# A change to a kernel

A Trainium2 kernel in raw Bass. Each change is traced through the code before it is run; then its result is given, and at the end why.

## The inputs

From the reference program:

~~~python
D_MODEL = 1024
BATCH = 1
SEQ = 1024
DEPTH = 1
DEC_BATCH = 8
DEC_SEQ = 8
PAST_LEN = 8192
PAGE_SIZE = 128
MIX_WIDTH = D_MODEL
C_CONV = MIX_WIDTH // 2
C_RWKV = MIX_WIDTH - C_CONV
HEAD_DIM = 64
N_HEADS = C_RWKV // HEAD_DIM
CONV_WIDTH = 31
D_DECAY_LORA = 64
D_AAA_LORA = 64
D_GATE_LORA = 128
D_SHIFT = 3 * C_RWKV + D_DECAY_LORA + D_AAA_LORA + D_GATE_LORA
D_IN = 2 * C_CONV + D_SHIFT
N_EXPERT_GROUPS = 4
EXPERTS_PER_GROUP = 8
TOP_K = 2
D_EXPERT = 256
RMS_EPS = 1e-6
LN_EPS = 1e-5
GN_EPS = 64e-5
RWKV_SPLITS = (C_RWKV, 2 * C_RWKV, 3 * C_RWKV, 3 * C_RWKV + D_DECAY_LORA,
               3 * C_RWKV + D_DECAY_LORA + D_AAA_LORA)
kernel_name = "hymba_conformer_rwkv7_hiermoe_step"
~~~

The reference program's inputs, by name, type and shape:

~~~text
x_prompt: float32 [1, 1024, 1024]
x_sample: float32 [8, 8, 1024]
state_conv: float32 [1, 8, 30, 512]
state_shift: float32 [1, 8, 1792]
state_wkv: float32 [1, 8, 8, 64, 64]
norm1_g: float32 [1, 1024]
w_in: float32 [1, 1024, 2816]
conv_w: float32 [1, 31, 512]
conv_b: float32 [1, 512]
conv_ln_g: float32 [1, 512]
conv_ln_b: float32 [1, 512]
mu_shift: float32 [1, 1792]
w0: float32 [1, 512]
w_decay_up: float32 [1, 64, 512]
a0: float32 [1, 512]
w_aaa_up: float32 [1, 64, 512]
w_gate_up: float32 [1, 128, 512]
k_k: float32 [1, 512]
k_a: float32 [1, 512]
r_k: float32 [1, 512]
gn_g: float32 [1, 512]
gn_b: float32 [1, 512]
w_out: float32 [1, 1024, 1024]
norm2_g: float32 [1, 1024]
w_router_group: float32 [1, 1024, 4]
b_router_group: float32 [1, 4]
w_router_expert: float32 [1, 1024, 32]
b_router_expert: float32 [1, 32]
w_exp_gate: float32 [1, 4, 8, 1024, 256]
w_exp_up: float32 [1, 4, 8, 1024, 256]
w_exp_down: float32 [1, 4, 8, 256, 1024]
norm_f_g: float32 [1024]
~~~

## The kernel

This version passes the check below. Parts that the changes do not touch are left out, as marked.

~~~python
from contextlib import ExitStack
import numpy as np
import concourse.bass as bass
from concourse import mybir
F32 = mybir.dt.float32
U32 = mybir.dt.uint32
F16 = mybir.dt.float16
ALU = mybir.AluOpType
ACT = mybir.ActivationFunctionType
AX = mybir.AxisListType
P = 128
D = 1024
# ... lines 13 to 16 left out
N = SEQ + NS
NT = SEQ // P + 1
C = 512
# ... lines 20 to 24 left out
ZT = DS // P
# ... lines 26 to 58 left out
def hybrid_decoder_step(nc, x_prompt, x_sample, state_conv, state_shift, state_wkv, norm1_g, w_in, conv_w, conv_b,
# ... lines 60 to 64 left out
    with ctx:
# ... lines 66 to 88 left out
        before = chmean
# ... lines 90 to 96 left out
        w0_all, w_da, w_g = (late[:, k * C:(k + 1) * C] for k in range(3))
# ... lines 98 to 109 left out
        O_ZS = 0
# ... lines 111 to 116 left out
        O_EX = O_CO + CT * N
        zs = at(O_ZS, ZT, N)
# ... lines 119 to 134 left out
        ps = ctx.enter_context(nc.psum_tensor("ps", [P, 8, 512], F32))
# ... lines 136 to 140 left out
        w_aa = at(O_EX + N, C)
# ... lines 142 to 145 left out
        PIECES = [(n0, min(n0 + C, N)) for n0 in range(0, N, C)]
# ... lines 147 to 149 left out
        R0, K0, V0, WA0, GL0 = 0, 4, 8, 12, 13
# ... lines 151 to 159 left out
        lw = take(C)
# ... lines 161 to 176 left out
        rk8 = lw.rearrange("p (h n) -> p h n", h=CT)
# ... lines 178 to 237 left out
        w_rt = w_da[:, 0:DC * (NG + NE)].rearrange("p (c n) -> p c n", c=DC)
        b_rt = w0_all[:, 0:NG + NE]
# ... lines 240 to 302 left out
        assert O_W >= O_XN and O_W + RW * WSZ <= O_CO
        off[0] = O_W + RW * WSZ
        wgu.append(take(2, DC, F))
        wd = take(2, D)
        hT = take(2, P)
        g_idx = [sb(f"g_idx{s}", [P, 1], U32) for s in range(2)]
        s_idx = [sb(f"s_idx{s}", [P, 1], U32) for s in range(2)]
        yk = [at(O_XN + i * TOPK * D, TOPK, D) for i in range(NT)]
        fin = [v[:, 0, :] for v in yk]
        fin_sq = [v[:, 1, :] for v in yk]
        s_last = sb("s_last", [P, 1], U32)
        def banks(b, n=1):
            return ps[:, b:b + n, :].rearrange("p b n -> p (b n)")
        const_ready = sem("const_ready")
        pool_chain = sem("pool_chain")
        dve_chain = sem("dve_chain")
        tables_in = sem("tables_in")
        tables_psum = sem("tables_psum")
        tables_done = sem("tables_done")
        gain1_in = sem("gain1_in")
        x_loaded = [sem(f"x_loaded{s}") for s in range(3)]
        sq_done, std_done, xn_done, eps_ready = sem("sq_done"), sem("std_done"), sem("xn_done"), sem("eps_ready")
        rms_eps, gn_eps = stat[:, 7, 4:5], stat[:, 7, 5:6]
        xT_psum, xT_act, xT_dve = sem("xT_psum"), sem("xT_act"), sem("xT_dve")
        w_loaded = [sem(f"w_loaded{s}") for s in range(6)]
        proj_done = sem("proj_done")
        sig_done = sem("sig_done")
        z_ready = sem("z_ready")
        zs_done, last_done, hx_ready, conv_tap = sem("zs_done"), sem("last_done"), sem("hx_ready"), sem("conv_tap")
        tail_psum, tail_copied = sem("tail_psum"), sem("tail_copied")
        tanh_done = sem("tanh_done")
        decay_psum, decay_sum, decay_done, lw_done = (sem(n) for n in ("decay_psum", "decay_sum", "decay_done", "lw_done"))
        iclr_psum, iclr_done, ksq_done = sem("iclr_psum"), sem("iclr_done"), sem("ksq_done")
        knorm_part, knorm_root, knorm_done = sem("knorm_part"), sem("knorm_root"), sem("knorm_done")
        rnb_done, kback_psum, kk_done, gl_tanh, gl_done = (sem(n) for n in ("rnb_done", "kback_psum", "kk_done", "gl_tanh",
                                                                            "gl_done"))
        tails_out = sem("tails_out")
        cmean_psum, cdev_done, csq_done, cvar_part = (sem(n) for n in ("cmean_psum", "cdev_done", "csq_done",
                                                                       "cvar_part"))
        cvar_done, cstd_done, csum_done = sem("cvar_done"), sem("cstd_done"), sem("csum_done")
        ln_step, ln_sig, ln_done = sem("ln_step"), sem("ln_sig"), sem("ln_done")
        c_psum, e_done, prod_done, prod2_done = sem("c_psum"), sem("e_done"), sem("prod_done"), sem("prod2_done")
        ar_done = sem("ar_done")
        tok_psum, tok_done = sem("tok_psum"), sem("tok_done")
        gb_psum, gk_psum, gb_done, gk_done, pt_done = (sem(n) for n in (
            "gb_psum", "gk_psum", "gb_done", "gk_done", "pt_done"))
        yl_psum, mm_done, xx_psum, x_done = (sem(n) for n in ("yl_psum", "mm_done", "xx_psum", "x_done"))
        u_out, u_in, blk_done, inv_out, inv_in = (sem(n) for n in ("u_out", "u_in", "blk_done", "inv_out", "inv_in"))
        rhs_psum, rhs_done, u_psum, u_done = (sem(n) for n in ("rhs_psum", "rhs_done", "u_psum", "u_done"))
        s_psum, s_sum, s_done, y_psum, y_done = (sem(n) for n in ("s_psum", "s_sum", "s_done", "y_psum", "y_done"))
        def conv_tile(i, r):
            return co[:, :, i * P:i * P + r]
        def conv_sig(i, r):
            return (yT[:, i + 1, :, :] if i < NT - 2 else kb)[:, :, 0:r]
        def tokens_of(i):
            return P if i < NT - 1 else NS
        def chunks_of(i):
# ... lines 360 to 365 stand in the diff
        s_loaded, s8_psum, s8_in = sem("s_loaded"), sem("s8_psum"), sem("s8_in")
        a8_done, uv8_done, s8_done = sem("a8_done"), sem("uv8_done"), sem("s8_done")
        gdev_done, gsq_done, gvar_done, gstd_done, grstd_done = (sem(n) for n in (
            "gdev_done", "gsq_done", "gvar_done", "gstd_done", "grstd_done"))
        yn_done, tr_psum, aff_done, yadd_done = sem("yn_done"), sem("tr_psum"), sem("aff_done"), sem("yadd_done")
        rk_done, rk_psum, rk_used = sem("rk_done"), sem("rk_psum"), sem("rk_used")
        gate_psum, mix_done = sem("gate_psum"), sem("mix_done")
        inv8_psum = sem("inv8_psum")
        def tokens_rows(i):
            return ytok[i % 2] if i < NT - 1 else y8
        def groups(v, i):
            n = 4 * chunks_of(i)
            return v.rearrange("p c h n -> p (c h) n")[:, 0:n, :]
        def logit_bank(i):
            return 7 if i == NT - 2 else 6
        def var_bank(p):
            return 7 if p else 6
        def proj_bank(q):
            return 3 * (q % 2) if q < MT - 1 else 5
        def proj_parts(q):
            b = proj_bank(q)
            return ps[:, b:b + 2, 0:PW], ps[:, b + 2, 0:S0], ps[:, b + 2, S0:S0 + NS]
        def halves(v):
            return v.rearrange("p (b n) -> p b n", b=2)
        def rk_of(i):
            return rkp if i < NT - 1 else rk8
        tables2_in = sem("tables2_in")
        o_psum, h_done, xn2_done = sem("o_psum"), sem("h_done"), sem("xn2_done")
        xn2_stored = [sem(f"xn2_stored{s}") for s in range(2)]
        lg_psum, lg_done = sem("lg_psum"), sem("lg_done")
        g_rows = sb("g_rows", [P, NGR], U32)
        s_rows = sb("s_rows", [P, NGR], U32)
        unit_slot = sb("unit_slot", [1, NUP], U32)
        unit_need = sb("unit_need", [1, NUP], U32)
        expert_ends = sb("expert_ends", [1, NE], U32)
        expert_ids = sb("expert_ids", [1, NE], U32)
        last_turn = sb("last_turn", [1, 1], U32)
        w_k = shift0[:, :, :].rearrange("p t b -> p (t b)")[:, 0:TOPK * NT].rearrange("p (k i) -> p k i", k=TOPK)
        turns_ready = sem("turns_ready")
        iota_done, softmax_in, softmax_done = sem("iota_done"), sem("softmax_in"), sem("softmax_done")
        cum_done, rank_psum, onehot_done, onehot_used, idx_done = (sem(n) for n in (
            "cum_done", "rank_psum", "onehot_done", "onehot_used", "idx_done"))
        wgu_in = w_loaded[0:RW]
        wgu_0 = [16 * len(range(s, MT, 6)) for s in range(RW)]
        rows_ready = sem("rows_ready")
        wd_in = [w_loaded[5], *x_loaded]
        wd_0 = [16 * len(range(5, MT, 6))] + [16 + 16 * (NT // 3)] * 3
        gu_here, wd_here, gu_copied, down_copied = (sem(n) for n in ("gu_here", "wd_here", "gu_copied", "down_copied"))
        xg_zero = sem("xg_zero")
        pool_past_waits = sem("pool_past_waits")
        gi_ready, si_ready = sem("gi_ready"), sem("si_ready")
        xg_in = [sem(f"xg_in{s}") for s in range(2)]
        ye_out = [sem(f"ye_out{s}") for s in range(2)]
        gu_psum, gs_done, gmul_done, hx_done, ht_psum, ht_done = (sem(n) for n in (
            "gu_psum", "gs_done", "gmul_done", "hx_done", "ht_psum", "ht_done"))
        yd_psum, ye_act, ye_dve = sem("yd_psum"), sem("ye_act"), sem("ye_dve")
        yk_in = [*w_loaded, *x_loaded]
# ... lines 423 to 445 left out
        def _(sp):
# ... lines 447 to 468 left out
            sp.dma_start(w0_all[:, :], w0[0, :].partition_broadcast(P)).then_inc(tables_in, 16)
            sp.dma_start(w_da[0:64, :], w_decay_up[0]).then_inc(tables_in, 16)
            sp.dma_start(w_aa[64:128, :], w_aaa_up[0]).then_inc(tables_in, 16)
# ... lines 472 to 519 left out
            sp.wait_ge(decay_sum, NT)
# ... lines 521 to 644 left out
            for n in range(NT):
                result_out(n)
            sp.wait_ge(fin_out[0], 16 + 16 * ((NT + 1) // 2))
            sp.wait_ge(fin_out[1], 16 + 16 * (NT // 2))
            sp.wait_ge(fin_stored, 16 + 32 * (CT + 1))
            sp.wait_ge(tails_out, 16 * 13)
        N_TABLES = 18
        @block.gpsimd
        def _(pool):
            step = [0]
            def link(ins):
                step[0] += 1
                ins.then_inc(pool_chain, 1)
                pool.wait_ge(pool_chain, step[0])
            def select(v, cmp, base, cm, pattern, fill=0.0):
                link(pool.affine_select(out=v, in_=v, compare_op=cmp, fill=fill, base=base, pattern=pattern,
                                        channel_multiplier=cm))
            link(pool.memset(ident[:, :], 0.0))
            select(ident[:, :], ALU.not_equal, 0, 1, [[-1, P]], 1.0)
            pool.sem_inc(const_ready, 1)
            link(pool.memset(tri_cum[:, :, :, :], LOGW))
            select(tri_cum[:, 0, :, :], ALU.is_ge, 0, -1, [[64, 2], [1, 64]])
            select(tri_cum[:, 1, :, :], ALU.is_ge, -1, -1, [[64, 2], [1, 64]])
            for e in range(2):
                select(tri_cum[:, e, :, :], ALU.is_ge, 0, 1, [[-64, 2], [0, 64]])
            link(pool.memset(tri_cum8[:, :, :], LOGW))
            select(tri_cum8[:, 0, :], ALU.is_ge, 0, -1, [[1, 64]])
            select(tri_cum8[:, 1, :], ALU.is_ge, -1, -1, [[1, 64]])
            for e in range(2):
                select(tri_cum8[:, e, :], ALU.is_ge, 0, 1, [[-ST, SB], [0, ST]])
            link(pool.memset(mask_ar[0:64, :, :], 1.0))
            select(mask_ar[0:64, 0, :], ALU.is_ge, -1, -1, [[1, 64]])
            select(mask_ar[0:64, 1, :], ALU.is_ge, 0, -1, [[1, 64]])
            link(pool.memset(mask_ar8[0:64, :, :], 1.0))
            select(mask_ar8[0:64, 0, :], ALU.is_ge, -1, -1, [[1, 64]])
            select(mask_ar8[0:64, 1, :], ALU.is_ge, 0, -1, [[1, 64]])
            for e in range(2):
                select(mask_ar8[0:64, e, :], ALU.is_ge, 0, 1, [[-ST, SB], [0, ST]])
            link(pool.memset(mask_lv[0:64, :, :], 1.0))
            for k in range(4, LV):
                m = 1 << k
                v = mask_lv[0:64, k - 4, :]
                select(v, ALU.is_ge, -m, 1, [[-2 * m, 32 // m], [0, 2 * m]])
                select(v, ALU.is_ge, 2 * m - 1, -1, [[2 * m, 32 // m], [0, 2 * m]])
                select(v, ALU.is_ge, m - 1, 0, [[0, 32 // m], [-1, 2 * m]])
                select(v, ALU.not_equal, 0, 1, [[-1, 64]], 1.0)
            link(pool.memset(rowmask[0:64, :], 1.0))
            select(rowmask[0:64, :], ALU.is_ge, 0, 1, [[-ST, SB]])
            select(rowmask[0:64, :], ALU.is_ge, ST - 1, -1, [[ST, SB]])
            link(pool.memset(seqmask[:, :, :], 1.0))
            select(seqmask[:, :, :], ALU.is_ge, 0, 0, [[-ST, SB], [1, 64]])
            select(seqmask[:, :, :], ALU.is_ge, ST - 1, 0, [[ST, SB], [-1, 64]])
            for m, v in ((headsum, 1.0), (headmean, 1.0 / HD)):
                link(pool.memset(m[:, :], 0.0))
                link(pool.memset(m[0:64, 0:64], v))
                link(pool.memset(m[64:128, 64:128], v))
            link(pool.memset(head_sel[:, :, :], 0.0))
# ... lines 702 to 709 stand in the diff
            link(pool.memset(chmean[:, :], 1.0 / C))
            pool.memset(ones[:, :], 1.0).then_inc(const_ready, 1)
            def scaled_r_k(j):
                r = tokens_of(j)
                t = slice(j * P, j * P + r)
                pool.wait_ge(e_done, 3 * j + 1)
                if j >= 3:
                    pool.wait_ge(y_psum, 2 * (j - 2))
                pool.tensor_tensor(AR[j % 3][:, :, 1, 0:r], zs[:, R0:R0 + CT, t], e_in[:, :, 0:r], ALU.mult)\
                    .then_inc(ar_done, 1)
                if r == P:
                    pool.tensor_copy(e_last[j % 3], e_in.rearrange("p h (c n) -> p h c n", c=2)[:, :, :, 63])
                pool.wait_ge(kk_done, 2 * j + 2)
                link(pool.tensor_tensor(zs[:, K0:K0 + CT, t], zs[:, K0:K0 + CT, t], th[:, :, 0:r], ALU.mult))
                pool.wait_ge(e_done, 3 * j + 2)
                if j >= 1:
                    pool.wait_ge(tok_psum, 3 * j)
                    pool.wait_ge(gk_psum, j)
                else:
                    pool.wait_ge(zs_done, ZT - 1)
                pool.tensor_tensor(kt[:, :, 0:r], zs[:, K0:K0 + CT, t], e_neg[:, :, 0:r], ALU.mult)\
                    .then_inc(prod2_done, 1)
            for j in range(ZT):
                q = NCONV + j
                zt = ORDER[q] - 8
                if j == ZT - 1:
                    scaled_r_k(0)
                zb = zbuf[j % 2] if j < ZT - 1 else z_last
                pool.wait_ge(z_ready, j + 1)
                pool.tensor_copy(lastz[:, zt, 0:1], zb[:, SEQ:SEQ + 1])
                pool.tensor_copy(lastz[:, zt, 1:1 + SB], zb[:, 1 + SEQ:].rearrange(
                    "p (b t) -> p b t", b=SB)[:, :, ST]).then_inc(last_done, 1)
            pool.wait_ge(gain1_in, 32)
            pool.wait_ge(tables_in, 16 * (N_TABLES + 3))
            pool.wait_ge(tails_out, 16 * 5)
            pool.memset(SS[0], 0.0).then_inc(s_done, 1)
            def r_times_k(i):
                r = tokens_of(i)
                t = slice(i * P, i * P + r)
                pool.wait_ge(prod2_done, i + 1)
                if 1 <= i < NT - 1:
                    pool.wait_ge(rk_psum, i)
                pool.tensor_tensor(rk_of(i)[:, :, 0:r], zs[:, R0:R0 + CT, t], zs[:, K0:K0 + CT, t], ALU.mult)\
                    .then_inc(rk_done, 1)
            def y_scaled(i):
                y = groups(tokens_rows(i), i)
                pool.wait_ge(grstd_done, i + 1)
                pool.tensor_tensor(y, y, gvar[:, 0:y.shape[1]].unsqueeze(2).broadcast_to(y.shape), ALU.mult)\
                    .then_inc(yn_done, 1)
            def y_plus_bonus(i):
                r = tokens_of(i)
                pool.wait_ge(aff_done, i + 1)
                pool.wait_ge(rk_used, i + 1)
                pool.tensor_tensor(yT[:, i, :, 0:r], yT[:, i, :, 0:r], gaf[:, :, 0:r], ALU.add).then_inc(yadd_done, 1)
            for j in range(NT):
                if j >= 3:
                    y_scaled(j - 3)
# ... lines 767 to 859 left out
        def _(act):
# ... lines 861 to 896 left out
            def decay_tanh(j):
                r = tokens_of(j)
                act.wait_ge(decay_sum, j + 1)
                act.activation(lw[0:r, :], lw[0:r, :], ACT.Tanh, scale=0.5).then_inc(decay_done, 1)
                act.wait_ge(decay_done, j + 1)
                act.activation(lw[0:r, :], lw[0:r, :], ACT.Identity, scale=0.5, bias=stat[0:r, 7, 2:3]).then_inc(lw_done, 1)
# ... lines 903 to 931 left out
            def conv_square(p):
                n0, n1 = PIECES[p]
# ... lines 934 to 955 left out
            for q, t in enumerate(ORDER):
# ... lines 957 to 981 left out
                if j == 1:
                    tail_copy(0)
                    act.wait_ge(zs_done, 1)
                    act.activation(zs[0:64, WA0, :], zs[0:64, WA0, :], ACT.Tanh).then_inc(tanh_done, 1)
                if j == 2:
                    tail_copy(1)
                if 2 <= j <= 5:
# ... lines 989 to 994 left out
                    act.activation(ksq, zs[:, K0 + j - 2, :], ACT.Square, scale=prm[:, kc:kc + 1]).then_inc(ksq_done, 1)
# ... lines 996 to 1099 left out
            for j in range(NT):
# ... lines 1101 to 1154 left out
                if j == 0:
                    act.wait_ge(zs_done, ZT)
                    act.activation(zs[:, GL0, :], zs[:, GL0, :], ACT.Tanh, scale=0.5).then_inc(gl_tanh, 1)
                    act.wait_ge(cvar_done, len(PIECES))
# ... lines 1159 to 1279 left out
        def _(pe):
            pe.wait_ge(const_ready, 1)
            def tables():
                pe.wait_ge(tables_in, 16 * N_TABLES)
                pe.wait_ge(xT_act, NT - 1)
                pe.wait_ge(xT_dve, NT - 1)
                tb = banks(3)
                pe.transpose(tb[:, 0:NPR], ld_prm[0:NPR, :], ident[0:NPR, 0:NPR])
                pe.transpose(tb[:, 64:64 + W * CT], ld_cw[0:W * CT, :], ident[0:W * CT, 0:W * CT])
                for t in range(ZT):
                    pe.transpose(tb[:, 192 + SB * t:192 + SB * (t + 1)], ld_shift[0:SB, t * P:(t + 1) * P],
                                 ident[0:SB, 0:SB])
                for h in range(2):
                    for c in range(CT):
                        ins = pe.transpose(banks(6 + h)[:, c * 4 * HB:(c + 1) * 4 * HB],
                                           ld_conv[0:4 * HB, h, c * P:(c + 1) * P], ident[0:4 * HB, 0:4 * HB])
                ins.then_inc(tables_psum, 1)
            for i in range(NT):
                r = rows_of(i)
                pe.wait_ge(xn_done, i + 1)
                if i >= 2:
                    pe.wait_ge(xT_act, i - 1)
                    pe.wait_ge(xT_dve, i - 1)
                for c in range(DC):
                    ins = pe.transpose(banks(4 + 2 * (i % 2) + c // 4)[:, (c % 4) * P:(c % 4) * P + r],
                                       xn[i % 2][0:r, c * P:(c + 1) * P], ident[0:r, 0:r])
                ins.then_inc(xT_psum, 1)
                if i == 5:
                    pe.wait_ge(w_loaded[0], 16)
                if i >= 5:
                    for c in range(2 * i - 10, 2 * i - 8):
                        pe.matmul(banks(0)[:, 0:PW], win[0][:, c, :], xnT[:, c, 0:PW], start=(c == 0), stop=(c == DC - 1))
            tables()
            pe.wait_ge(xT_act, NT)
            pe.wait_ge(xT_dve, NT)
            def conv_tails(k):
                if k == 0:
                    pe.wait_ge(hx_ready, CT)
                    srcs = [hx[:, c, SEQ:SEQ + HB] for c in range(CT)]
                else:
                    b0, b1 = TG[k - 1]
                    srcs = [hx[:, c, HB + SEQ + b0 * SK:HB + SEQ + b1 * SK] for c in range(CT)]
                    if k >= 2:
                        pe.wait_ge(tail_copied, k)
                for m, src in enumerate(srcs):
                    ins = pe.transpose(banks(7 if k else 6)[0:src.shape[1], m * P:(m + 1) * P], src, ident[:, :])
                ins.then_inc(tail_psum, 1)
            def shift_tails(g):
                if g:
                    pe.wait_ge(tail_copied, 4 + g)
                for m, t in enumerate(range(4 * g, min(4 * g + 4, ZT))):
                    ins = pe.transpose(banks(7)[0:1 + SB, m * P:(m + 1) * P], lastz[:, t, :], ident[:, :])
                ins.then_inc(tail_psum, 1)
            def key_squares(hp):
                pe.wait_ge(ksq_done, hp + 1)
                if hp == 0:
                    pe.wait_ge(tail_copied, 1)
                for i in range(NT):
                    r = rows_of(i)
                    ins = pe.matmul(banks(6)[0:r, i * 8 + 2 * hp:i * 8 + 2 * hp + 2], ksq[:, i * P:i * P + r],
                                    head_sel[:, hp, 2 * hp:2 * hp + 2], start=True, stop=True)
# ... lines 1341 to 1353 stand in the diff
                pe.wait_ge(rnb_done, j + 1)
                for hp in range(CT):
                    ins = pe.transpose(banks(6)[:, hp * P:hp * P + r], rnb[0:r, hp * P:(hp + 1) * P], ident[0:r, 0:r])
                ins.then_inc(kback_psum, 1)
            def conv_mean(p):
                n0, n1 = PIECES[p]
                if p == 0:
                    pe.wait_ge(decay_sum, 1)
                else:
                    pe.wait_ge(cdev_done, p)
                if p < 2:
                    pe.wait_ge(csum_done, p + 1)
                    pe.matmul(banks(7), chmean[:, :], csum, start=True, stop=True).then_inc(cmean_psum, 1)
                    return
                for c in range(CT):
                    ins = pe.matmul(banks(7)[:, 0:n1 - n0], chmean[:, :], co[:, c, n0:n1], start=(c == 0),
                                    stop=(c == CT - 1))
                ins.then_inc(cmean_psum, 1)
            def conv_var(p):
                n0, n1 = PIECES[p]
                if p < 2:
                    if p == 0:
                        pe.wait_ge(kk_done, 1)
                    else:
                        pe.wait_ge(cdev_done, 2)
                    pe.wait_ge(csum_done, p + 3)
                    pe.matmul(banks(var_bank(p)), chmean[:, :], csum, start=True, stop=True).then_inc(cvar_part, 1)
                    return
                pe.wait_ge(csq_done, p + 1)
                pe.wait_ge(cvar_done, 2)
                pe.wait_ge(cdev_done, 3)
                for c in range(CT):
                    ins = pe.matmul(banks(var_bank(p))[:, 0:n1 - n0], chmean[:, :], sqt[p][:, c, 0:n1 - n0], start=(c == 0),
                                    stop=(c == CT - 1))
                ins.then_inc(cvar_part, 1)
            def between(j):
                if j == 0:
                    conv_tails(0)
                if j == 1:
                    conv_tails(1)
                if 3 <= j <= 6:
                    key_squares(j - 3)
                if j == 4:
                    conv_tails(2)
                if j == 6:
                    conv_tails(3)
# ... lines 1400 to 1406 stand in the diff
                    conv_mean(0)
                if j == 10:
                    pe.wait_ge(iclr_done, 1)
                    key_norms(0)
                    conv_mean(1)
                if j == 11:
                    conv_var(0)
                if j == 12:
                    conv_var(1)
            def cumulate(j):
                r = tokens_of(j)
                pe.wait_ge(lw_done, j + 1)
                if j:
                    pe.wait_ge(tok_done, 3 * j)
                else:
                    pe.wait_ge(z_ready, ZT - 1)
                for hp in range(CT):
                    if r == P:
                        for c in range(2):
                            t = slice(c * 64, c * 64 + 64)
                            ins = pe.matmul(banks(c)[:, hp * P:(hp + 1) * P], lw[t, hp * P:(hp + 1) * P],
                                            tri_cum[t, :, c, :], start=True, stop=True)
                    else:
                        ins = pe.matmul(banks(0)[:, hp * P:hp * P + P], lw[0:r, hp * P:(hp + 1) * P],
                                        tri_cum8[:, :, :].rearrange("p e t -> p (e t)"), start=True, stop=True)
                ins.then_inc(c_psum, 1)
            for q in range(MT):
                pe.wait_ge(w_loaded[q % 6], 16 * (q // 6 + 1))
                if q == 1:
                    pe.wait_ge(tables_done, 1)
                    pe.wait_ge(const_ready, 2)
                if q >= 2:
                    if q - 2 < NCONV:
                        if (q - 2) % 2 == 0:
                            pe.wait_ge(sig_done, (q - 2) // 2 + 1)
                        else:
                            pe.wait_ge(hx_ready, (q - 2) // 2 + 1)
                    else:
                        pe.wait_ge(z_ready, q - 2 - NCONV + 1)
                if q == MT - 1:
                    pe.wait_ge(cdev_done, 2)
                    pe.wait_ge(cvar_done, 1)
                for piece in range(0 if q else 1, 3):
                    n0, n1 = PROJ[piece]
                    if q == MT - 1 and piece == 2:
                        pe.wait_ge(cvar_done, 2)
                    for c in range(DC):
                        ins = pe.matmul(banks(proj_bank(q) + piece)[:, 0:n1 - n0], win[q % 6][:, c, :], xnT[:, c, n0:n1],
                                        start=(c == 0), stop=(c == DC - 1))
                    if q == MT - 1 and piece == 0:
                        cumulate(0)
                ins.then_inc(proj_done, 1)
                between(q - NCONV)
            def heads(dst, lhs, rhs, first=True, last=True, alone=False):
                for hp in range(CT):
                    for p in (0, 64):
                        h = slice(p, p + 64)
# ... lines 1464 to 1543 left out
                for c in range(chunks_of(i)):
                    for hp in range(CT):
                        for p in (0, 64):
                            h = slice(p, p + 64)
                            ins = pe.matmul(banks(b)[h, hp * P + c * 64:hp * P + c * 64 + 64],
                                            tokens_rows(i)[h, c, hp, :], ident[h, h], start=True, stop=True)
                ins.then_inc(tr_psum, 1)
            def gate(i, b):
                r = tokens_of(i)
                pe.wait_ge(aff_done, i + 1)
                pe.wait_ge(gl_done, 1)
                for hp in range(CT):
                    ins = pe.matmul(banks(b)[:, hp * P:hp * P + r], w_g[:, hp * P:(hp + 1) * P],
                                    zs[:, GL0, i * P:i * P + r], start=True, stop=True)
                ins.then_inc(gate_psum, 1)
            def state_in(hp):
                if hp == 0:
                    pe.wait_ge(s_loaded, 16 + 32 * CT)
                    pe.wait_ge(x_done, level_count(NT - 2, 5, 1))
                else:
                    pe.wait_ge(s8_in, 3 + hp)
                for b in range(SB):
                    ins = pe.transpose(banks(5)[:, b * 64:b * 64 + 64], s_raw[hp][:, b, :], ident[0:64, 0:64])
                ins.then_inc(s8_psum, 1)
            def sample_inverse(n):
                low, high = banks(6)[:, 0:256], banks(6)[:, 256:512]
                if n == 0:
                    pe.wait_ge(pt_done, NT)
                    for hp in range(CT):
                        for p in (0, 64):
                            h = slice(p, p + 64)
                            ins = pe.matmul(low[h, hp * 64:hp * 64 + 64], inv_u[h, hp, :], ident[h, h], start=True,
                                            stop=True)
                else:
                    pe.wait_ge(s8_in, n)
                if n == 1:
                    heads(low, inv_v, inv_u, alone=True)
                    ins = heads(high, inv_u, inv_v, alone=True)
                if n == 2:
                    heads(low, inv_v2, inv_p, alone=True)
                    ins = heads(high, inv_u2, inv_v2, alone=True)
                if n == 3:
                    pe.wait_ge(blk_done, 2 * NT - 1)
                    ins = heads(low, inv_v4, inv_x2, alone=True)
                ins.then_inc(inv8_psum, 1)
            for j in range(NT):
                i = j - 1
                r = tokens_of(j)
                pe.wait_ge(prod_done, j + 1)
                pe.wait_ge(ar_done, j + 1)
                pe.wait_ge(gk_done, j)
                gram(j, bt, gb_psum)
                if j == 0:
                    pe.wait_ge(zs_done, ZT - 1)
                    to_tokens(j, 0, zs[:, V0:V0 + CT, 0:P])
                    to_tokens(j, 1, bt)
                    pe.wait_ge(z_ready, ZT)
# ... lines 1601 to 1607 stand in the diff
                        pe.wait_ge(rk_used, j - 1)
# ... lines 1609 to 1623 stand in the diff
                pe.wait_ge(prod2_done, j + 1)
                pe.wait_ge(gb_done, j + 1)
                gram(j, kt, gk_psum)
                if j:
                    level_y(i, 5)
                pe.wait_ge(tok_done, 3 * j + 1)
                to_tokens(j, 0, kt)
                if j < NT - 1:
                    pe.wait_ge(iclr_done, j + 2)
                    key_norms(j + 1)
                else:
                    sample_inverse(2)
                if j:
                    level_x(i, 5)
                if j >= 3:
                    pe.wait_ge(tok_done, 3 * j + 2)
                    to_channels(j - 3, 1)
                if j == NT - 1:
                    state_in(0)
                if j:
                    chain_u(i, 0)
                    if j == NT - 1:
                        pe.wait_ge(tok_done, 3 * NT)
                    bonus(i)
                    chain_s(i, 0)
                    if j == NT - 1:
                        sample_inverse(3)
                    chain_y(i, 0)
                    if j == NT - 1:
                        state_in(1)
                    chain_rhs(i, 1)
                if j < NT - 1:
                    pe.wait_ge(tok_done, 3 * j + 3)
                    if j >= 3:
                        pe.wait_ge(aff_done, j - 2)
                    cumulate(j + 1)
                if j == 0:
                    conv_var(2)
                if j == NT - 1:
                    state_in(2)
                if j:
                    chain_u(i, 1)
                if j >= 3:
                    gate(j - 3, 4)
                if j == NT - 1:
                    state_in(3)
                if j:
                    chain_s(i, 1)
                    chain_y(i, 1)
            pe.wait_ge(s_sum, 2 * (NT - 1))
            pe.wait_ge(rk_used, NT - 1)
            bonus(NT - 1)
            i8, n8 = NT - 1, 2 * (NT - 1)
            pe.wait_ge(tok_done, 3 * NT)
            pe.wait_ge(y_done, n8)
            pe.wait_ge(gk_done, NT)
            pe.wait_ge(s8_in, 3 + CT)
# ... lines 1681 to 1938 left out
        def _(dve):
            step = [0]
            def link(ins):
                step[0] += 1
                ins.then_inc(dve_chain, 1)
                dve.wait_ge(dve_chain, step[0])
# ... lines 1945 to 1958 left out
                dve.scalar_tensor_tensor(out=xn[i % 2][0:r, :], in0=x_in[i][0:r, :],
                                         scalar=stat[0:r, 3, i:i + 1], in1=gain[0:r, :], op0=ALU.mult,
                                         op1=ALU.mult).then_inc(xn_done, 1)
            def copy_T(i):
                dve.wait_ge(xT_psum, i + 1)
                r = rows_of(i)
                dve.tensor_copy(xnT[:, 4:8, i * P:i * P + r],
                                banks(5 + 2 * (i % 2)).rearrange("p (c n) -> p c n", c=4)[:, :, 0:r])\
                    .then_inc(xT_dve, 1)
            for i in range(NT):
                scale(i)
                if i >= 1:
                    copy_T(i - 1)
                if i == NT - 1:
                    copy_T(i)
                    dve.wait_ge(tables_psum, 1)
                    tb = banks(3)
                    dve.tensor_copy(prm[:, :], tb[:, 0:NPR])
                    dve.tensor_copy(cw[:, :, :].rearrange("p k c -> p (k c)"), tb[:, 64:64 + W * CT])
                    dve.tensor_copy(shift0[:, :, :].rearrange("p t b -> p (t b)"), tb[:, 192:192 + ZT * SB])
                    for h in range(2):
                        for c in range(CT):
                            ins = dve.tensor_copy(
                                hx[:, c, HB + SEQ:].rearrange("p (b k) -> p b k", b=SB)[:, 4 * h:4 * h + 4, 0:HB],
                                banks(6 + h)[:, c * 4 * HB:(c + 1) * 4 * HB].rearrange("p (b k) -> p b k", b=4))
                    link(ins)
                    half = [prm[:, PR[n][0]:PR[n][0] + CT] for n in ("k_a", "a0", "ln_g", "ln_b")]
                    for v in half:
                        ins = dve.tensor_scalar(v, v, 0.5, None, ALU.mult)
                    link(ins)
                    dve.tensor_scalar(om_ka[:, :], half[0], -1.0, 1.0, ALU.mult, ALU.add).then_inc(tables_done, 1)
            dve.wait_ge(const_ready, 2)
            for m in (mask_ar, mask_ar8, mask_lv, rowmask):
                flat = m[:, :] if len(m.shape) == 2 else m[:, :, :].rearrange("p a b -> p (a b)")
                dve.tensor_copy(flat[64:128, :], flat[0:64, :])
            taps = [(c, k) for c in range(CT) for k in range(W)]
            done = [0]
            def conv(n):
                for _ in range(n):
                    if done[0] == len(taps):
                        return
                    j = done[0]
                    c, k = taps[j]
                    w = cw[:, k, c:c + 1]
                    src_p = hx[:, c, k:k + SEQ]
                    src_s = hx[:, c, HB + SEQ:].rearrange("p (b k) -> p b k", b=SB)[:, :, k:k + ST]
                    dst_p, dst_s = co[:, c, 0:SEQ], co[:, c, SEQ:N].rearrange("p (b t) -> p b t", b=SB)
                    for m, (dst, src) in enumerate(((dst_p, src_p), (dst_s, src_s))):
                        if k == 0:
                            bias = prm[:, PR["conv_b"][0] + c:PR["conv_b"][0] + c + 1]
                            dve.tensor_scalar(dst, src, w, bias, ALU.mult, ALU.add).then_inc(conv_tap, 1)
                        else:
                            dve.wait_ge(conv_tap, 2 * j + m - 1)
                            dve.scalar_tensor_tensor(out=dst, in0=src, scalar=w, in1=dst, op0=ALU.mult,
                                                     op1=ALU.add).then_inc(conv_tap, 1)
                    done[0] += 1
            def decay_add(j):
# ... lines 2016 to 2022 stand in the diff
                k0 = PR["k_k"][0]
                for hp in range(CT):
                    ins = dve.scalar_tensor_tensor(out=kn[:, hp, 0:r], in0=zs[:, K0 + hp, j * P:j * P + r],
                                                   scalar=prm[:, k0 + hp:k0 + hp + 1],
                                                   in1=banks(6)[:, hp * P:hp * P + r], op0=ALU.mult, op1=ALU.mult)
                dve.wait_ge(iclr_done, j + 1)
                link(ins)
                dve.scalar_tensor_tensor(out=kb[:, :, 0:r], in0=th[:, :, 0:r], scalar=1.0, in1=kn[:, :, 0:r],
                                         op0=ALU.add, op1=ALU.mult).then_inc(kk_done, 1)
            def scaled_a_b(j):
                r = tokens_of(j)
                dve.wait_ge(kk_done, 2 * j + 1)
                dve.wait_ge(e_done, 3 * j + 2)
                if j >= 1:
                    dve.wait_ge(tok_psum, 3 * j - 1)
                dve.scalar_tensor_tensor(out=bt[:, :, 0:r], in0=kb[:, :, 0:r], scalar=0.5, in1=e_neg[:, :, 0:r],
                                         op0=ALU.mult, op1=ALU.mult)
                dve.wait_ge(e_done, 3 * j + 3)
                if j >= 3:
                    dve.wait_ge(y_psum, 2 * (j - 2))
                dve.scalar_tensor_tensor(out=AR[j % 3][:, :, 0, 0:r], in0=kn[:, :, 0:r], scalar=-1.0, in1=e_ex[:, :, 0:r],
                                         op0=ALU.mult, op1=ALU.mult).then_inc(prod_done, 1)
            def conv_centre(p):
                n0, n1 = PIECES[p]
                dve.wait_ge(cmean_psum, p + 1)
                dve.tensor_tensor(co[:, :, n0:n1], co[:, :, n0:n1], banks(7)[:, 0:n1 - n0].unsqueeze(1)
                                  .broadcast_to([P, CT, n1 - n0]), ALU.subtract).then_inc(cdev_done, 1)
            def conv_sum(n):
                p = n % 2
                n0, n1 = PIECES[p]
                if n == 0:
                    dve.wait_ge(conv_tap, 2 * CT * W)
                    dve.wait_ge(knorm_part, CT)
                elif n == 1:
                    dve.wait_ge(cmean_psum, 1)
                elif n == 2:
                    dve.wait_ge(cmean_psum, 2)
                    dve.wait_ge(csq_done, 1)
                else:
                    dve.wait_ge(cvar_part, 1)
                    dve.wait_ge(csq_done, 2)
                src = co[:, :, n0:n1] if n < 2 else sqt[p]
                dve.tensor_reduce(csum, src.rearrange("p c n -> p n c"), AX.X, ALU.add).then_inc(csum_done, 1)
            def conv_eps(p):
                n0, n1 = PIECES[p]
                dve.wait_ge(cvar_part, p + 1)
                dst = conv_rstd[0][:, n0:n1] if n1 <= SEQ else conv_rstd[1]
                dve.tensor_scalar(dst, banks(var_bank(p))[:, 0:n1 - n0], LN_EPS, None, ALU.add).then_inc(cvar_done, 1)
            def shifted_mix(j, t, zb, zd):
                dve.wait_ge(z_ready, j + 1)
                if j >= 1:
                    dve.wait_ge(zs_done, j)
                dve.tensor_tensor(zd[:, 0:SEQ], zb[:, 0:SEQ], zb[:, 1:1 + SEQ], ALU.subtract)
                zsm = zb[:, 1 + SEQ:].rearrange("p (b t) -> p b t", b=SB)
                link(dve.tensor_tensor(zd[:, SEQ:N].rearrange("p (b t) -> p b t", b=SB), zsm[:, :, 0:ST],
                                       zsm[:, :, 1:], ALU.subtract))
                mu = prm[:, PR["mu"][0] + t - 8:PR["mu"][0] + t - 7]
                dve.scalar_tensor_tensor(out=zs[:, t - 8, 0:SEQ], in0=zd[:, 0:SEQ], scalar=mu, in1=zb[:, 1:1 + SEQ],
                                         op0=ALU.mult, op1=ALU.add)
                dve.scalar_tensor_tensor(out=zs[:, t - 8, SEQ:N].rearrange("p (b t) -> p b t", b=SB),
# ... lines 2083 to 2231 left out
            def bonus_v(i):
                r = tokens_of(i)
                dve.wait_ge(rk_psum, i + 1)
                dve.tensor_tensor(yT[:, i, :, 0:r], banks(bonus_bank(i)).rearrange("p (h n) -> p h n", h=CT)[:, :, 0:r],
                                  zs[:, V0:V0 + CT, i * P:i * P + r], ALU.mult).then_inc(rk_used, 1)
# ... lines 2237 to 2243 left out
            for j in range(NT - 1):
# ... lines 2245 to 2282 left out
                if j == 0:
                    conv_eps(2)
                    dve.wait_ge(gl_tanh, 1)
                    dve.tensor_scalar(zs[:, GL0, :], zs[:, GL0, :], 0.5, 0.5, ALU.mult, ALU.add).then_inc(gl_done, 1)
# ... lines 2287 to 2646 left out
~~~

## The check

Each version is built for the chip and then run in the instruction-level simulator with its race detector on. The run must end, and the outputs must be finite and agree with the reference within bounds. A version can fail by a data race, a semaphore race, a deadlock, NaN or inf, wrong values, a read of memory that it has not written, or a refusal by the build. The simulator fills memory that was never written with NaN and refuses most reads of bytes that still belong to an earlier tile.

## Change 1, to the kernel above

~~~diff
--- before.py
+++ after.py
@@ -360,6 +360,8 @@
             return 2 if i < NT - 1 else 1
         def level_count(i, k, c):
             return 4 * i + 2 * (k - 4) + c + 1
+        def decay_bank(j):
+            return (7, 6)[j] if j < 2 else 1
         def bonus_bank(i):
             return 5 if i < NT - 2 else 0
         fin_psum, fin_copied, fin_stored = sem("fin_psum"), sem("fin_copied"), sem("fin_stored")
@@ -702,8 +704,6 @@
             for hp in range(CT):
                 link(pool.memset(head_sel[0:64, hp, 2 * hp:2 * hp + 1], 1.0))
                 link(pool.memset(head_sel[64:128, hp, 2 * hp + 1:2 * hp + 2], 1.0))
-            link(pool.memset(w_da[64:128, :], 0.0))
-            link(pool.memset(w_aa[0:64, :], 0.0))
             link(pool.memset(head_back[:, :, :], 0.0))
             for hp in range(CT):
                 select(head_back[:, hp, :], ALU.not_equal, 2 * hp, -1, [[1, 2], [0, 64]], 1.0)
@@ -1341,13 +1341,13 @@
                 ins.then_inc(knorm_part, 1)
             def decay(j, b):
                 r = tokens_of(j)
-                pe.matmul(banks(b)[0:r, :], zs[:, WA0, j * P:j * P + r], w_da, start=True, stop=True)\
+                pe.matmul(banks(b)[0:r, :], zs[0:64, WA0, j * P:j * P + r], w_da[0:64, :], start=True, stop=True)\
                     .then_inc(decay_psum, 1)
             def iclr(j):
                 r = tokens_of(j)
                 for hp in range(CT):
-                    ins = pe.matmul(banks(6)[:, hp * P:hp * P + r], w_aa[:, hp * P:(hp + 1) * P],
-                                    zs[:, WA0, j * P:j * P + r], start=True, stop=True)
+                    ins = pe.matmul(banks(6)[:, hp * P:hp * P + r], w_aa[64:P, hp * P:(hp + 1) * P],
+                                    zs[64:P, WA0, j * P:j * P + r], start=True, stop=True)
                 ins.then_inc(iclr_psum, 1)
             def key_norms(j):
                 r = tokens_of(j)
@@ -1400,7 +1400,7 @@
                 if j == 8:
                     pe.wait_ge(tanh_done, 1)
                     pe.wait_ge(tail_copied, 4)
-                    decay(0, 7)
+                    decay(0, decay_bank(0))
                     pe.wait_ge(knorm_root, 1)
                     iclr(0)
                 if j == 9:
@@ -1601,7 +1601,9 @@
                     conv_mean(2)
                 if j < NT - 1:
                     pe.wait_ge(kk_done, 2 * j + 1)
-                    decay(j + 1, 6)
+                    decay(j + 1, decay_bank(j + 1))
+                    if j:
+                        iclr(j + 1)
                 if j:
                     to_tokens(j, 0, zs[:, V0:V0 + CT, j * P:j * P + r])
                     if j >= 2:
@@ -1609,15 +1611,18 @@
                     if j >= 4:
                         pe.wait_ge(mix_done, j - 3)
                     level_y(i, 4)
-                if j < NT - 1:
-                    pe.wait_ge(decay_sum, j + 2)
-                    iclr(j + 1)
-                else:
+                if j == 0:
+                    pe.wait_ge(decay_sum, 2)
+                    iclr(1)
+                if j == NT - 1:
                     sample_inverse(0)
+                if j == 1:
+                    pe.wait_ge(cvar_done, len(PIECES))
                 if j:
                     chain_rhs(i, 0)
                     level_x(i, 4)
                 if j:
+                    pe.wait_ge(decay_sum, min(j + 2, NT))
                     to_tokens(j, 1, bt)
                 if j == NT - 1:
                     sample_inverse(1)
@@ -2016,7 +2021,7 @@
                 r = tokens_of(j)
                 dve.wait_ge(decay_psum, j + 1)
                 dve.wait_ge(c_psum, j)
-                dve.tensor_tensor(lw[0:r, :], banks(6 if j else 7)[0:r, :], w0_all[0:r, :], ALU.add).then_inc(decay_sum, 1)
+                dve.tensor_tensor(lw[0:r, :], banks(decay_bank(j))[0:r, :], w0_all[0:r, :], ALU.add).then_inc(decay_sum, 1)
             def keys(j):
                 r = tokens_of(j)
                 dve.wait_ge(kback_psum, j + 1)
~~~

### Trace

1. The diff, hunk by hunk.
 - `decay_bank(j)`: bank 7 for j=0, 6 for j=1, 1 from j=2.
 - Pool: the zero memsets of `w_da[64:128]` and `w_aa[0:64]` go.
 - `decay` contracts over partitions 0-63, `iclr` over 64-127. Output shapes stay.
 - `between(8)`: `decay(0, 7)`, the same bank as before.
 - Main PE loop: `decay(j+1, decay_bank(j+1))`, and for 1 ≤ j < NT-1 `iclr(j+1)` into bank 6 directly after it.
 - The `decay_sum >= j+2` wait before iclr stays only for j=0. New waits: `cvar_done >= 3` at j=1, and `decay_sum >= min(j+2, NT)` before `to_tokens(j, 1, bt)`.
 - DVE: `decay_add` reads `banks(decay_bank(j))`.

2. Sizes. SEQ is 1024 and NS is 64, so N=1088 and NT=9. `PIECES` has 3 entries. Tile 8 has 64 tokens.

3. Do the halved contractions keep the values? Before, w_da rows 64-127 were zero and w_aa rows 0-63 were zero, so those rows added nothing. `w_da[0:64, :]` and `w_aa[64:128, :]` come by DMA in `tables_in`. Activation writes Tanh into `zs[0:64, WA0, :]`, and `tanh_done` is waited for before decay(0). The sums are equal.

4. Does anything still read the rows no longer zeroed? `w_rt` is a view of all partitions of w_da. Its load is not printed. On the SP queue a `wait_ge(decay_sum, NT)` stands printed, and zero rows could not serve as router weights in the passing version. For w_aa the only printed reader is iclr, now on rows 64-127. The pool chain counts with `step[0]`, so two fewer links shift no constant, and `const_ready` still reaches 2.

5. Operand legality. decay: both operands start at partition 0 with 64 rows. iclr: both start at 64 with 64 rows. Each output is one bank at most: 512 fp32 for decay, 4×128 for iclr. Row starts 0 and 64 are legal tile positions.

6. The halved rows create different row tiles. The Trainium skill's PSUM page says that two TensorE writes from different row tiles of one tiling mode into one bank and quadrant collide; its quoted AWS guide speaks of access at the same time and leaves the synchronization to software. Are decay (rows 0-63) and iclr (rows 64-127) ever in flight together in one bank? At setup, decay(0) is in bank 7 and iclr(0) in 6. At j=0, decay(1) is in bank 6, then `pe.wait_ge(decay_sum, 2)`, then iclr(1) in bank 6: decay_add reads after decay_psum, so the first write has ended. From j=1, the banks are 1 and 6. No overlap.

7. Bank 1 before decay(j+1), j=1: who touched it? cumulate(1) wrote it for c=1. Exponentials read it, counted by e_done. `scaled_a_b(1)` waits `e_done >= 6` before its prod_done, and PE waits `prod_done >= 2` at the top of trip 1. to_tokens(0,1) was released by `tok_done >= 3` before cumulate(1). Both users are finished.

8. Bank 1 in a middle trip, j=4: `to_channels(0, 1)` ran in trip 3 and `aff_done >= 1` was waited for before cumulate(4). `prod_done >= 5` implies `e_done >= 15`. At j=7 decay(8) writes 64 partitions of bank 1 under the same waits. j=8 issues no decay.

9. Between decay(j+1) and its read, does PE write bank 1? It issues iclr (6), to_tokens(j,0), level_y(i,4), chain_rhs(i,0), level_x(i,4). The bodies of the helpers are left out. The call order helps: `level_y(i,5)` and `level_x(i,5)` run while to_tokens(j,1) still waits for its reader (`tok_done 3j+2` comes later). chain calls run while to_channels(j-3,1) is unread until the aff_done wait. If those helpers used bank 1 the passing version would already clobber it, provided bank choice does not depend on level or chunk. The first gram is followed at once by to_tokens(0,1), which keeps gram out of bank 1 too. No printed conflict.

10. to_tokens(j,1) overwrites bank 1. The new wait before it is `decay_sum >= min(j+2, 9)`: 3 at j=1, 9 at j=7, 9 at j=8. decay_sum gets one increment per tile, nine in all, so j=8 can be met. At j=0 to_tokens(0,1) precedes decay(1), which is in bank 6.

11. Bank 6 before the earlier iclr(j+1): the key_norms(j) transposes are read by keys(j) through kn. A `link(ins)` completes that, then kb increments kk_done. `kk_done >= 2j+1` stands before decay and iclr alike. The old decay wrote bank 6 at this very point. At j=7 it wrote only 64 partitions while iclr writes 128, but the kk_done wait covers all partitions of keys(7)'s read.

12. After iclr, who writes bank 6 next? key_norms(j+1) waits `iclr_done >= j+2`. level_y(i,4) ran with decay live in bank 6 before, so it is not there. sample_inverse starts at j=8; key_norms(8)'s read is closed by `prod_done >= 9`, since scaled_a_b waits for kk_done 17.

13. Could iclr earlier make ACT overwrite `th` before tile j's readers? Pool reads th after `kk_done 2j+2`. The ACT code for iclr is omitted. The old chain to iclr(j+1) was, among others, kk_done 2j+1, prod_done, ar_done and decay_sum; the printed decay_add waits name only decay_psum and c_psum. None of these orders Pool's read, so a separate guard must already exist somewhere, and a guard after Pool's read also covers the op for kk_done 2j+2. That guard could sit in the unseen DVE stretch before decay_add; this remains the weak spot.

14. What did the moved decay_sum wait order for chain_rhs? At j=1 decay_sum 3 came after conv_eps(2), which reads bank 7. The new `cvar_done >= 3` restates that. At j=8 the old code had no decay_sum wait before chain_rhs and level_x (there `sample_inverse(0)` waits for `pt_done`), so those calls likely carry their own waits for the steady state.

15. Deadlock? decay_add(j+1) needs decay_psum j+2 and c_psum j+1; cumulate(j) was issued the trip before. PE's wait only moves later, and iclr gains no new condition. conv_eps(2) needs cvar_part from conv_var(2), issued in trip 0, before trip 1 waits on cvar_done. No cycle appears. The decay_sum wait is still before cumulate(j+1), and lw is also guarded by `lw_done`.

16. Weighing: values are unchanged, decay and iclr are separated by bank or by a wait, and each moved wait has a replacement. The riskiest new access is decay(j+1) in bank 1, closed before by `pe.wait_ge(prod_done, j + 1)` and after by `pe.wait_ge(decay_sum, min(j + 2, NT))`. The remaining doubt is an ordering in the omitted ACT or DVE code that leaned on the old position. The forecast is a pass.

Verdict before the run: it passes the check (chance of passing: 80 in 100).

### Result

The version passed the check. It also gave the right result on a Trainium2 chip.

## Why change 1 passed

A near version failed with a data race:

~~~text
PsumBankConflict: PSUM bank conflict (core 0): PE WRITE(ps) and the earlier DVE READ(ps) both use PSUM bank 7, partitions 0-31, and nothing orders them: the earlier instruction is DVE instruction #424 and engine PE is only synchronized with DVE instructions through #423.
Prior Instruction I-10503 : DVE TensorScalarPtr wait:S[cvar_part]>=3 out=[dt.float32@arena_set+29056:[[46796, 128], [1, 64]]] in=[dt.float32@ps_set+3584:[[4096, 128], [1, 64]], 0.00001] op0=AluOpType.add reverse0=False op1=AluOpType.bypass reverse1=False apply_transpose=False is_tensor_scalar_addr=False is_scalar_tensor_tensor=False is_tensor_tensor_scan=False negate_second_output=False  update:S[cvar_done]++1
[cut]
~~~

From that version to this one:

~~~diff
--- before.py
+++ after.py
@@ -1617,4 +1617,6 @@
                 if j == NT - 1:
                     sample_inverse(0)
+                if j == 1:
+                    pe.wait_ge(cvar_done, len(PIECES))
                 if j:
                     chain_rhs(i, 0)
~~~

The easiest place to break was bank 7 in trip j=1. `var_bank(2)` is 7, so `conv_eps(2)` reads the 64 columns that `conv_var(2)` wrote there. Change 1 takes `pe.wait_ge(decay_sum, j + 2)` away from before `chain_rhs(i, 0)` and `level_x(i, 4)`; a later wait, before `to_tokens(j, 1, bt)`, comes too late for them. The old wait for 3 likely covered `conv_eps(2)` through DVE issue order.

The near version lacks only the two lines `if j == 1:` and `pe.wait_ge(cvar_done, len(PIECES))`. Its message names a DVE instruction waiting `S[cvar_part]>=3`, reading 64 elements at `ps_set+3584` (7×512) and adding 0.00001: `conv_eps(2)`, DVE #424. PE was synchronized only through #423. The message does not name the PE writer; likely it is in `chain_rhs(0, 0)` or `level_x(0, 4)`, whose banks are not printed.

`conv_eps` increments `cvar_done` once per piece, so 3 means that this read has completed. The deciding rule is the Trainium skill's PSUM page: two engines need ordering per bank and quadrant, and the message reports the conflict in bank 7, partitions 0-31. The passing kernel before the change was likely protected by `decay_sum`.

The trace in hindsight. Step 14 decided it: it tied the removed `decay_sum` wait at j=1 to the bank 7 read and named `cvar_done >= 3` as the replacement. Step 16 instead called decay in bank 1 the riskiest access; the near version's run shows a failure at bank 7.

Step 9 is false where it says "The first gram is followed at once by to_tokens(0,1)": a `zs_done` wait and `to_tokens(j, 0, ...)` stand between, and the bodies are left out, so that inference about bank 1 is unproven.

Step 9 on helper banks, step 4 on the router load and step 13 on `th` rested on left-out lines. The pass settles those doubts for the checked run: no race or wrong value was found. The correct chip result is a separate observation.

To carry over. When a semaphore wait is moved later past PE work, list every read by the other engine that it also covered through issue order, including one-off reads such as `conv_eps(2)` in a single trip, and check that each PSUM bank concerned still has a wait before its next writer.
